# A change to a kernel

A Trainium2 kernel in raw Bass for eight cores. Each change is traced through the code before it is run; then its result is given, and at the end why.

## The inputs

From the reference program:

~~~python
D_MODEL = 1024
BATCH = 1
SEQ = 256
DEPTH = 1
ATTN_HEADS = 8
ATTN_HEAD_DIM = 64
ATTN_W = ATTN_HEADS * ATTN_HEAD_DIM
ROT_DIM = ATTN_HEAD_DIM // 4
ROPE_THETA = 500000.0
MOBA_BLOCK = 256
MOBA_TOPK = 3
MOBA_Q_CHUNK = 32
MLSTM_HEADS = 4
MLSTM_HEAD_DIM = 128
MLSTM_W = MLSTM_HEADS * MLSTM_HEAD_DIM
MLSTM_CHUNK = 64
CONV_WIDTH = 4
PEER_HEADS = 8
PEER_N_KEYS = 128
PEER_N_EXPERTS = PEER_N_KEYS * PEER_N_KEYS
PEER_KEY_DIM = 256
PEER_HALF = PEER_KEY_DIM // 2
PEER_TOPK = 16
PEER_TOKEN_CHUNK = 128
EPS = 1e-6
IN_SPLITS = (ATTN_W, ATTN_W, ATTN_W, MLSTM_W, MLSTM_W, MLSTM_W, MLSTM_W,
             MLSTM_HEADS, MLSTM_HEADS, D_MODEL, D_MODEL)
IN_COLS = sum(IN_SPLITS)
kernel_name = "hybrid_moba_mlstm_peer_block"
_drawn_inputs = setup_inputs
def setup_inputs(seed: int = 0) -> dict:
    key = jax.random.key(seed)
    ks = jax.random.split(key, 24)
    D = D_MODEL
    nrm = lambda k, shape, s: jax.random.normal(k, shape, jnp.float32) * s
    gain = lambda k, shape: 1.0 + 0.02 * jax.random.normal(k, shape, jnp.float32)
    return {
        "x": nrm(ks[0], (BATCH, SEQ, D), 1.0),
        "mix_norm_w": gain(ks[1], (D,)),
        "w_in": nrm(ks[2], (D, IN_COLS), D ** -0.5),
        "q_norm_w": gain(ks[3], (ATTN_HEAD_DIM,)),
        "k_norm_w": gain(ks[4], (ATTN_HEAD_DIM,)),
        "conv_w": nrm(ks[5], (CONV_WIDTH, 2 * MLSTM_W), CONV_WIDTH ** -0.5),
        "conv_b": nrm(ks[6], (2 * MLSTM_W,), 0.01),
        "igate_b": nrm(ks[7], (MLSTM_HEADS,), 0.1),
        "fgate_b": 3.0 + jax.random.uniform(ks[8], (MLSTM_HEADS,), jnp.float32, 0.0, 3.0),
        "mlstm_norm_w": gain(ks[9], (MLSTM_W,)),
        "w_attn_branch": nrm(ks[10], (ATTN_W, D), ATTN_W ** -0.5),
        "w_mlstm_branch": nrm(ks[11], (MLSTM_W, D), MLSTM_W ** -0.5),
        "merge_b": nrm(ks[12], (2, D), 0.01),
        "w_out": nrm(ks[13], (D, D), D ** -0.5),
        "ffn_norm_w": gain(ks[14], (D,)),
        "peer_w_query": nrm(ks[15], (D, PEER_HEADS * PEER_KEY_DIM), D ** -0.5),
        "peer_keys_1": nrm(ks[16], (PEER_HEADS, PEER_N_KEYS, PEER_HALF), PEER_HALF ** -0.5),
        "peer_keys_2": nrm(ks[17], (PEER_HEADS, PEER_N_KEYS, PEER_HALF), PEER_HALF ** -0.5),
        "peer_w_down": nrm(ks[18], (PEER_N_EXPERTS, D), D ** -0.5),
        "peer_w_up": nrm(ks[19], (PEER_N_EXPERTS, D), 0.5),
    }
def setup_inputs(seed=0):
    import zlib
    import numpy as np
    out = dict(_drawn_inputs(seed))
    spreads = {}
    factors = {'q_norm_w': 5.434,
     'k_norm_w': 4.594,
     'conv_b': 3.701,
     'igate_b': 64.0,
     'mlstm_norm_w': 2.921,
     'merge_b': 6.482}
    for name, (base, spread) in spreads.items():
        noise = np.random.default_rng([zlib.crc32(name.encode()), seed]).standard_normal(out[name].shape)
        drawn = base * np.exp(spread * noise) if base else spread * noise
        out[name] = __import__('jax').numpy.asarray(drawn.astype(out[name].dtype))
    for name, factor in factors.items():
        out[name] = (out[name] * factor).astype(out[name].dtype)
    return out
~~~

## The kernel

This version passes the check below. Parts that the changes do not touch are left out, as marked.

~~~python
from contextlib import ExitStack
import numpy as np
import concourse.bass as bass
from concourse import mybir
CORES = 8
T, D = 256, 1024
OWN = T // CORES
FIRST = T - OWN
TT, KD = T // 128, D // 128
AH, AD = 8, 64
MH, MD = 4, 128
PAIRS = AH // 2
ROT = AD // 4
CONV = 4
HALO = 2 * OWN
PH, NK, TOPK = 8, 128, 16
GROUPS, GH = 2, PH // 2
EPS = 1e-6
BIG = 1e30
LOWEST = -3.4028234663852886e38
COL = {}
_at = 0
for _n, _w in (("aq", 512), ("ak", 512), ("av", 512), ("mq", 512), ("mk", 512), ("mv", 512),
               ("mo", 512), ("mi", MH), ("mf", MH), ("ga", D), ("gm", D)):
    COL[_n] = _at
    _at += _w
CHUNKS = [("mk", 0), ("mq", 0), ("mv", 0), ("ak", 0), ("aq", 0), ("av", 0), ("mo", 0), ("ga", 0), ("ga", 1),
          ("gm", 0), ("gm", 1), ("wab", 0), ("wmb", 0), ("wo", 0), ("wo", 1),
          ("wq", 0), ("wq", 1), ("wq", 2), ("wq", 3)]
KV = ("mk", "mv", "ak", "av")
BRANCH = ("wab", "wmb")
INDEX = {_c: _i for _i, _c in enumerate(CHUNKS)}
KV_ORDER = [_c for _c in CHUNKS if _c[0] in KV]
OWN_ORDER = [_c for _c in CHUNKS if _c[0] not in KV]
CE = 4096
UE = CE // 2
UNIT_COLS = UE // KD
BLOCKS = {_n: 2 if _n in BRANCH or _n == "mq" else 1 for _n, _ in OWN_ORDER}
RING = 6
POOL_LO = 704
EXPERT = 2 * D
GRING = RING * CE // EXPERT
GATHERS = GROUPS * TOPK
VEC = {}
_at = 0
for _n, _w in (("mixw", KD), ("ffw", KD), ("cw", CONV * 2 * MH), ("cb", 2 * MH), ("mnw", MH), ("mb", 2 * KD),
               ("qnw", 1), ("knw", 1)):
    VEC[_n] = _at
    _at += _w
NVEC = _at
CON = {}
_at = 0
for _n, _w in (("tri", TT * OWN), ("sel", OWN), ("iota", TOPK)):
    CON[_n] = (_at, _w)
    _at += _w
NCON = _at
LAST = GATHERS - 3
COLS = D // GH
PIECES = [("down", LAST + k, 0, D) for k in range(3)] + [("up", LAST + k, D, D) for k in range(2)]
PIECES += [("col%d" % j, GATHERS - 1, D + COLS * j, COLS) for j in range(GH)]
SPREADS = 3
FILL = {LAST - 3: (512,), LAST - 2: (512, 512), LAST - 1: (512,) * 5, LAST: (256,)}
GF = 32
GHALF = 64
MISC = {_n: _i for _i, _n in enumerate(("r", "krot0", "krot1", "kss", "qss", "qrot", "gb", "S0", "S1", "ST",
                                        "num", "PT", "PV", "hss", "x2ss", "sc0", "sc1"))}
ROOTS = {"r": 2, "kss": 3, "qss": 4, "hss": 5, "x2ss": 6}
def build(nc, a, out):
    f32, f32r, u32 = mybir.dt.float32, mybir.dt.float32r, mybir.dt.uint32
    ALU, ACT, AXX = mybir.AluOpType, mybir.ActivationFunctionType, mybir.AxisListType.X
    keep = ExitStack()
    sems = {}
    def S(name):
        if name not in sems:
            sems[name] = keep.enter_context(nc.semaphore(name))
        return sems[name]
    def sb(name, shape, dt=f32):
        return keep.enter_context(nc.sbuf_tensor(name, shape, dt))
    class Link:
        def __init__(self, eng, name):
            self.eng, self.sem, self.n = eng, S(name), 0
        def mark(self, ins):
            self.n += 1
            ins.then_inc(self.sem, 1)
        def settle(self):
            self.eng.wait_ge(self.sem, self.n)
        def __call__(self, ins):
            self.mark(ins)
            self.settle()
    with keep:
# ... lines 91 to 113 left out
        rcol = sb("rcol", [128, 2 * TT])
        hbuf = sb("hbuf", [128, KD * HALO])
        xown = sb("xown", [128, KD, OWN])
        nat = sb("nat", [128, 2, 2 * 128])
# ... lines 118 to 122 left out
        arow = sb("arow", [128, 4, 2])
        aT = sb("aT", [128, PAIRS, OWN])
        hm = sb("hm", [128, 3, MH * OWN])
        mos = sb("mos", [128, MH * OWN])
        gate = sb("gate", [128, 2 * KD, OWN])
        yT = sb("yT", [128, 2, KD, OWN])
        rb2 = sb("rb2", [128, OWN])
        kv = keep.enter_context(nc.psum_tensor("kv", [128, 4, 512], f32))
        own = keep.enter_context(nc.psum_tensor("own", [128, 2, 512], f32))
        misc = keep.enter_context(nc.psum_tensor("misc", [128, 2, 512], f32))
# ... lines 133 to 148 left out
        result = nat[:].rearrange("p i n -> p (i n)")[:, 0:D // GH]
        acc = kv[:, 0, 0:D // GH]
# ... lines 151 to 158 left out
        pq = va[:, 0, :].rearrange("p (k t) -> p k t", t=OWN)
        cosw, rotw = mkbuf[:, 3 * T:4 * T], hm[:, 0, :]
        pscale = ksq[:, 0:2 * T]
        sel4 = gate[0:MH].rearrange("p k t -> p (k t)").rearrange("p (h n) -> p h n", h=MH)
        con4 = yT[0:MH].rearrange("p i k t -> p i (k t)")
        grow = mkbuf[0:MH, 0:3 * T].rearrange("p (i t) -> p i t", i=3)
        hown = hbuf[:].rearrange("p (k t) -> p k t", k=KD)
        h2 = hbuf[:, 0:KD * OWN].rearrange("p (k t) -> p k t", k=KD)
        x2sq, x2 = yT[:, 1], gate[:, 0:KD, :]
        rI, rLF, rTMP = range(3)
        rG, rNM, rT = rI, rLF, rTMP
# ... lines 170 to 179 left out
        total = vmf[:, 480:482]
        last_rows = vmf[:, 482:482 + len(PIECES)].bitcast(u32)
        spread = vmf[:, 512:512 + SPREADS * OWN].rearrange("p (i t) -> p i t", i=SPREADS)
        def const(name):
            at, w = CON[name]
            return con[:, at:at + w]
        def vcol(name, i=0, n=1):
            return vec[:, VEC[name] + i:VEC[name] + i + n]
        def bank(name):
            return misc[:, MISC[name] % 2, :]
        def own_place(o):
            return kv[:, 1, :] if o % 3 == 2 else own[:, o % 3, :]
        def raw_unit(u):
            n = INDEX[KV_ORDER[u // 2]]
            return ring[:, n % RING, UE * (u % 2):UE * (u % 2) + UE]
        def by_pair(ap):
            return ap.rearrange("p (h t) -> p h t", h=4)
        blk = keep.enter_context(nc.Block())
        @blk.sync
        def _(sp):
            def chunk(n):
                if n >= RING:
                    old = CHUNKS[n - RING]
                    if old[0] in KV:
                        u = 2 * KV_ORDER.index(old) + 2
                        sp.wait_ge(S("lo_dve"), u)
                        sp.wait_ge(S("lo_pool"), u)
                    else:
                        sp.wait_ge(S("own_done"), OWN_ORDER.index(old) + 1)
                for i in range(2):
                    sp.dma_start(ring[:, n % RING, UE * i:UE * i + UE], a["weights"][n, i]).then_inc(
                        S("raw%d_%d" % (n % RING, i)), 16)
            sp.dma_start(pack[:], a["pack"]).then_inc(S("pack_loaded"), 16)
            sp.dma_start(xT[:], a["xT"]).then_inc(S("x_loaded"), 16)
            for n in range(3):
                chunk(n)
            sp.dma_start(gbias[:], a["gbias"]).then_inc(S("gates_loaded"), 16)
            sp.dma_start(con4, a["con4"]).then_inc(S("gates_loaded"), 16)
            sp.dma_start(sel4, a["sel4"]).then_inc(S("gates_loaded"), 16)
            sp.dma_start(smask[0:OWN], a["smask"]).then_inc(S("con_loaded"), 16)
            sp.wait_ge(S("angles_blank"), 2)
            for i in range(2):
                sp.dma_start(angles[AD * i:AD * i + ROT], a["angles"]).then_inc(S("con_loaded"), 16)
            for n in range(3, len(CHUNKS)):
                if CHUNKS[n] == ("wq", 2):
                    sp.wait_ge(S("st_done"), 1)
                    sp.dma_start(mkbuf[:, 0:2 * PH * NK], a["keysT"]).then_inc(S("keys_loaded"), 16)
                chunk(n)
            sp.wait_ge(S("result"), 1)
            sp.dma_start(out[0:64], result[0:64]).then_inc(S("stored0"), 16)
            sp.wait_ge(S("result"), 2)
            sp.dma_start(out[64:128], result[64:128]).then_inc(S("stored1"), 16)
            sp.wait_ge(S("stored0"), 16)
            sp.wait_ge(S("stored1"), 16)
        @blk.gpsimd
        def _(pool):
            P = nc.gpsimd
            link = Link(pool, "pool_link")
            def lo(u):
                pool.wait_ge(S("w_hi"), u + 1)
                if u >= 2:
                    pool.wait_ge(S("unit_done"), u - 1)
                P.tensor_tensor(wlo[:, u % 2, 0:POOL_LO], raw_unit(u)[:, 0:POOL_LO], whi[:, u % 2, 0:POOL_LO].bitcast(f32),
                                ALU.subtract).then_inc(S("lo_pool"), 1)
            P.memset(eps[:], EPS).then_inc(S("eps_ready"), 1)
            P.memset(meanD[:], 1.0 / D).then_inc(S("ones_ready"), 1)
            P.memset(ones[:], 1.0).then_inc(S("ones_ready"), 1)
            P.memset(meanM[:], 1.0 / MD).then_inc(S("ones_ready"), 1)
            for i, blank in enumerate((1.0, 0.0)):
                P.memset(angles[:, i, :], blank).then_inc(S("angles_blank"), 1)
            P.memset(upk[:, :, 0:CONV - 1], 0.0).then_inc(S("pad_ready"), 1)
            lo(0)
            pool.wait_ge(S("x_squared"), 1)
            for n in (4, 2, 1):
                link(P.tensor_tensor(sq[:, 0:n], sq[:, 0:n], sq[:, n:2 * n], ALU.add))
            pool.sem_inc(S("x_sq_summed"), 1)
            lo(1)
            lo(2)
            lo(3)
            lo(4)
            pool.wait_ge(S("k_sigmoid"), 1)
            P.tensor_tensor(cvk, cvk, sgk, ALU.mult).then_inc(S("k_silu"), 1)
            pool.wait_ge(S("q_sigmoid"), 1)
            P.tensor_tensor(cvq[:], cvq[:], sgq[:], ALU.mult).then_inc(S("q_silu"), 1)
            for u in (5, 6, 7):
                lo(u)
            pool.wait_ge(S("rotary_weighted"), 2)
            pool.wait_ge(S("kv_taken"), 6)
            P.tensor_tensor(by_pair(kc), by_pair(kn), cosw.unsqueeze(1).broadcast_to([128, PAIRS, T]),
                            ALU.mult).then_inc(S("k_cos"), 1)
            pool.wait_ge(S("h2_ready"), 2)
            pool.wait_ge(S("r2_ready"), 1)
            r2 = rb2[:].unsqueeze(1).broadcast_to([128, KD, OWN])
            for j in range(GH):
                P.tensor_tensor(h2rep[:, :, j, :], h2, r2, ALU.mult).then_inc(S("h2_repeated"), 1)
            for i in range(GATHERS):
                grp, k = divmod(i, TOPK)
                slot = (i + EXPERT_SLOT0) % GRING
                if i % 8 == 0:
                    pool.wait_ge(S("experts_ready"), i // 8 + 1)
                if i == 0:
                    pool.wait_ge(S("own_done"), len(OWN_ORDER) - 2)
                if i == RING * 2 - 4:
                    pool.wait_ge(S("own_done"), len(OWN_ORDER))
                if i >= GRING:
                    pool.wait_ge(S("up_done"), i - GRING + 1)
                if i < LAST:
                    P.indirect_dma_start(gring[:, slot, :], None, a["experts"],
                                         bass.IndirectOffsetOnAxis(ap=expert[:, grp, k:k + 1], axis=0)).then_inc(S("row%d" % slot), 16)
            for col, (name, i, at, n) in enumerate(PIECES):
                P.indirect_dma_start(gring[:, (i + EXPERT_SLOT0) % GRING, at:at + n], None, a["experts"].rearrange("n (b d) -> (n b) d", d=n),
                                     bass.IndirectOffsetOnAxis(ap=last_rows[:, col:col + 1], axis=0)).then_inc(S("%s_of%d" % (name, i)), 16)
        @blk.scalar
        def _(act):
            A = nc.scalar.activation
            def root(name, dst, src):
                act.wait_ge(S("misc_full"), MISC[name] + 1)
                A(dst, src, ACT.Sqrt, bias=eps[0:dst.shape[0], :]).then_inc(S("root"), 1)
            def hi(u):
                n = INDEX[KV_ORDER[u // 2]]
                act.wait_ge(S("raw%d_%d" % (n % RING, u % 2)), 16 * (n // RING + 1))
                if u >= 2:
                    act.wait_ge(S("unit_done"), u - 1)
                    act.wait_ge(S("lo_dve"), u - 1)
                    act.wait_ge(S("lo_pool"), u - 1)
                A(whi[:, u % 2, :], raw_unit(u), ACT.Copy).then_inc(S("w_hi"), 1)
            def to_turn(name, j=0):
                o = OWN_ORDER.index((name, j))
                act.wait_ge(S("own_done"), o + 1)
                if o >= 2:
                    act.wait_ge(S("turned"), o - 1)
                n = 128 * BLOCKS[name]
                A(nat[:, o % 2, 0:n], own_place(o)[:, 0:n], ACT.Copy).then_inc(S("to_turn"), 1)
            act.wait_ge(S("eps_ready"), 1)
            A(rb2[:, 0:1], eps[:], ACT.Sqrt)
            for k in range(KD):
                act.wait_ge(S("x_weighted"), k + 1)
                A(xhi[:, k, :], xw[:, k, :], ACT.Copy).then_inc(S("x_hi"), 1)
            act.wait_ge(S("raw0_0"), 16)
            for i in range(2):
                half = slice(UE // 2 * i, UE // 2 * i + UE // 2)
                A(whi[:, 0, half], raw_unit(0)[:, half], ACT.Copy).then_inc(S("w_hi0"), 1)
            act.wait_ge(S("w_hi0"), 2)
            act.sem_inc(S("w_hi"), 1)
            act.wait_ge(S("x_loaded"), 16)
            A(scr[:], xTf, ACT.Square).then_inc(S("x_squared"), 1)
            hi(1)
# ... lines 327 to 329 left out
            hi(3)
            to_turn("mq")
            hi(4)
            act.wait_ge(S("k_conv"), 1)
            act.wait_ge(S("r_ready"), 1)
            A(sgk, cvk, ACT.Sigmoid).then_inc(S("k_sigmoid"), 1)
            hi(5)
            act.wait_ge(S("q_conv"), 1)
            A(sgq[:], cvq[:], ACT.Sigmoid).then_inc(S("q_sigmoid"), 1)
            hi(6)
            act.wait_ge(S("gates_read"), 1)
            A(grow[:, rTMP, :], grow[:, rTMP, :], ACT.Exp, scale=-1.0).then_inc(S("f_exp"), 1)
            act.wait_ge(S("f_exp"), 1)
            A(grow[:, rTMP, :], grow[:, rTMP, :], ACT.Ln, bias=1.0).then_inc(S("f_ln"), 1)
            hi(7)
            act.wait_ge(S("kv_taken"), 6)
            act.wait_ge(S("k_silu"), 1)
            A(ksq, kn, ACT.Square).then_inc(S("k_squared"), 1)
            to_turn("aq")
            act.wait_ge(S("own_taken"), OWN_ORDER.index(("aq", 0)) + 1)
            A(qn[:, 1, :], qn[:, 0, :], ACT.Square).then_inc(S("q_squared"), 1)
            act.wait_ge(S("con_loaded"), 48)
            for j in range(1, PAIRS):
                A(smask[OWN * j:OWN * j + OWN], smask[0:OWN], ACT.Copy).then_inc(S("mask_ready"), 1)
            root("kss", pscale, bank("kss"))
            root("qss", qn[:, 2, :], bank("qss")[:, 0:PAIRS * OWN])
            to_turn("mo")
            act.wait_ge(S("decay_sum"), 1)
            A(decay, decay, ACT.Exp).then_inc(S("decay_exp"), 1)
            A(floor, floor, ACT.Exp).then_inc(S("decay_exp"), 1)
            to_turn("ga", 0)
            act.wait_ge(S("s_max"), 1)
            for i in range(2):
                A(p[:, i, :], p[:, i, :], ACT.Exp, bias=arow[:, 1, i:i + 1], scale=AD ** -0.5,
# ... lines 364 to 366 left out
            A(rb2[:, 0:1], eps[:], ACT.Sqrt)
            to_turn("gm", 1)
            root("hss", hm[:, 0, :], bank("hss")[:, 0:MH * OWN])
            act.wait_ge(S("own_taken"), OWN_ORDER.index(("mo", 0)) + 1)
            A(mos[:], mos[:], ACT.Sigmoid).then_inc(S("mo_sigmoid"), 1)
            to_turn("wab")
            for i, name in enumerate(("ga", "gm")):
                act.wait_ge(S("own_taken"), OWN_ORDER.index((name, 1)) + 1)
                gg = gate[:, KD * i:KD * i + KD, :]
                A(gg, gg, ACT.Sigmoid).then_inc(S("gate_sigmoid"), 1)
            A(rb2[:, 0:1], eps[:], ACT.Sqrt)
            to_turn("wmb")
            to_turn("wo", 0)
            to_turn("wo", 1)
            root("x2ss", rb2[:], bank("x2ss")[:, 0:OWN])
            to_turn("wq", 0)
            to_turn("wq", 1)
            act.wait_ge(S("xrep_full"), 1)
            A(xrep, xrp.rearrange("p b n -> p (b n)"), ACT.Copy).then_inc(S("xrep_ready"), 1)
            to_turn("wq", 2)
            to_turn("wq", 3)
            for grp in range(GROUPS):
                act.wait_ge(S("top_ready"), grp + 1)
                A(g[:, grp, :], g[:, grp, :], ACT.Exp, accum_out=total[:, grp:grp + 1]).then_inc(S("g_exp"), 1)
            for i in range(GATHERS):
                act.wait_ge(S("dot"), i + 1)
                A(acted[:, i:i + 1], dots[:, i:i + 1], ACT.Gelu).then_inc(S("gelu"), 1)
        @blk.vector
        def _(dve):
            V = nc.vector
            link = Link(dve, "dve_link")
            def lo(u):
                dve.wait_ge(S("w_hi"), u + 1)
                if u >= 2:
                    dve.wait_ge(S("unit_done"), u - 1)
                V.tensor_tensor(wlo[:, u % 2, POOL_LO:], raw_unit(u)[:, POOL_LO:], whi[:, u % 2, POOL_LO:].bitcast(f32),
                                ALU.subtract).then_inc(S("lo_dve"), 1)
            def full(name):
                dve.wait_ge(S("misc_full"), MISC[name] + 1)
                return bank(name)
            def free(ins):
                ins.then_inc(S("misc_free"), 1)
            def took(ins):
                ins.then_inc(S("own_taken"), 1)
            def own_bank(name, j=0, cols=4 * OWN):
                o = OWN_ORDER.index((name, j))
                dve.wait_ge(S("turned"), o + 1)
                return own_place(o)[:, 256:256 + cols]
            def evac_kv(u):
                dve.wait_ge(S("unit_done"), u + 1)
                src = kv[:, 2 * (u % 2):2 * (u % 2) + 2, 0:T]
                name, half = KV_ORDER[u // 2][0], u % 2
                if name in ("mk", "ak"):
                    dst = upk[:, 2 * half:2 * half + 2, CONV - 1:] if name == "mk" else by_pair(kn)[:, 2 * half:2 * half + 2, :]
                    V.tensor_tensor(dst, src, rb[:].unsqueeze(1).broadcast_to([128, 2, T]), ALU.mult).then_inc(S("kv_taken"), 1)
                else:
                    dst = (vm if name == "mv" else va)[:, :, UNIT_COLS * half:UNIT_COLS * half + UNIT_COLS]
                    link.mark(V.tensor_scalar(dst[:, 0, :], src[:, 0, :], rcol[:, 0:1], None, ALU.mult))
                    V.tensor_scalar(dst[:, 1, :], src[:, 1, :], rcol[:, 2:3], None, ALU.mult).then_inc(S("kv_taken"), 1)
            for i in range(2):
                for j in range(2):
                    V.memset(headmean[AD * i:AD * i + AD, AD * j:AD * j + AD], 1.0 / AD if i == j else 0.0).then_inc(S("headmean_ready"), 1)
            for table in (ident, rot):
                V.memset(table[:], 0.0).then_inc(S("tables_blank"), 1)
# ... lines 431 to 441 left out
            link.mark(V.reciprocal(rcol[:], rcol[:]))
            link(V.reciprocal(rb[:, T - HALO:], rb[:, T - HALO:]))
            V.tensor_tensor(hown, xw[:, :, T - HALO:], rb[:, T - HALO:].unsqueeze(1).broadcast_to([128, KD, HALO]),
                            ALU.mult).then_inc(S("hown_ready"), 1)
            free(V.reciprocal(rb[:, 0:T - HALO], rb[:, 0:T - HALO]))
            dve.wait_ge(S("misc_free"), 1)
            dve.sem_inc(S("r_ready"), 1)
# ... lines 449 to 452 left out
            dve.wait_ge(S("tables_blank"), 2)
            for j in range(GH):
                at = slice(OWN * j, OWN * j + OWN)
                V.tensor_copy(ident[at, at], const("sel")[at]).then_inc(S("ident_ready"), 1)
            dve.wait_ge(S("ident_ready"), GH)
            half = ROT // 2
            ident2, rot2 = (m[:].rearrange("p (i n) -> p i n", i=2) for m in (ident, rot))
            link.mark(V.tensor_scalar(rot2[:, :, 0:half], ident2[:, :, half:ROT], -1.0, None, ALU.mult))
            link(V.tensor_copy(rot2[:, :, half:ROT], ident2[:, :, 0:half]))
            V.tensor_scalar(rotw, rot[:], vcol("knw"), None, ALU.mult).then_inc(S("rotary_weighted"), 1)
            dve.wait_ge(S("pad_ready"), 1)
            dve.wait_ge(S("kv_taken"), 2)
            for tap in range(CONV):
                for h in range(MH):
                    src = upk[:, h, tap:tap + T]
                    w = vcol("cw", 2 * MH * tap + MH + h)
                    if tap == 0:
                        ins = V.tensor_scalar(cvk[:, h, :], src, w, vcol("cb", MH + h), ALU.mult, ALU.add)
                    else:
                        ins = V.scalar_tensor_tensor(out=cvk[:, h, :], in0=src, scalar=w, in1=cvk[:, h, :], op0=ALU.mult, op1=ALU.add)
                    link.mark(ins)
                link.settle()
            dve.sem_inc(S("k_conv"), 1)
            V.tensor_scalar(cosw, angles[:, 0, :], vcol("knw"), None, ALU.mult).then_inc(S("rotary_weighted"), 1)
            lo(4)
            evac_kv(2)
            evac_kv(3)
            src = own_bank("mq", cols=MH * HALO).rearrange("p (i h t) -> p i h t", i=2, h=MH)
            link(V.tensor_copy(upq[:, :, 0:CONV], src[:, 0, :, OWN - CONV:]))
            took(V.tensor_copy(upq[:, :, CONV:], src[:, 1]))
            dve.wait_ge(S("own_taken"), 1)
            wide = [128, MH, OWN]
            for tap in range(CONV):
                src = upq[:, :, tap + 1:tap + 1 + OWN]
                w = vcol("cw", 2 * MH * tap, MH).unsqueeze(2).broadcast_to(wide)
                if tap == 0:
                    link(V.tensor_tensor(cvq[:], src, w, ALU.mult))
                    link(V.tensor_tensor(cvq[:], cvq[:], vcol("cb", 0, MH).unsqueeze(2).broadcast_to(wide), ALU.add))
                else:
                    link(V.tensor_tensor(tq[:], src, w, ALU.mult))
                    link(V.tensor_tensor(cvq[:], cvq[:], tq[:], ALU.add))
            dve.sem_inc(S("q_conv"), 1)
            lo(5)
            dve.wait_ge(S("gates_loaded"), 48)
            dve.wait_ge(S("gates_full"), 1)
            src = own[:, 1, :]
            for r, at in ((rI, 0), (rLF, GF)):
                link.mark(V.tensor_copy(grow[:, r, :], src[at:at + MH, 0:T]))
            link.settle()
            for r, at in ((rI, GHALF), (rLF, GHALF + GF)):
                link.mark(V.tensor_tensor(grow[:, r, :], grow[:, r, :], src[at:at + MH, 0:T], ALU.add))
            link.settle()
            for r in (rI, rLF):
                link.mark(V.tensor_tensor(grow[:, r, :], grow[:, r, :], rb[0:MH, :], ALU.mult))
            link.settle()
# ... lines 508 to 514 left out
            lo(7)
            took(V.tensor_copy(qn[:, 0, :], own_bank("aq")))
            for i in range(2):
                free(V.tensor_tensor(by_pair(kr)[:, 2 * i:2 * i + 2, :], full("krot%d" % i).rearrange("p (h t) -> p h t", h=2),
# ... lines 519 to 551 left out
            V.tensor_tensor(qn[:, 3, :], qn[:, 1, :], qn[:, 2, :], ALU.add).then_inc(S("q_ready"), 1)
            src = full("gb")
            link.mark(V.tensor_copy(gcol[:], src[:, 0:TT * MH].rearrange("p (t h) -> p t h", t=TT)))
            rows = src[:, 8:8 + 2 * MH * OWN].rearrange("p (h i t) -> p i h t", h=MH, i=2)
            link.mark(V.tensor_copy(by_pair(floor), rows[:, 1]))
            for i in range(TT):
# ... lines 558 to 571 left out
            def take_gate(name, j):
                at = (0 if name == "ga" else KD) + 4 * j
                took(V.tensor_tensor(gate[:, at:at + 4, :], by_pair(own_bank(name, j)),
                                     vcol("mb", at, 4).unsqueeze(2).broadcast_to([128, 4, OWN]), ALU.add))
# ... lines 576 to 596 left out
            dve.wait_ge(S("misc_free"), MISC["num"] + 1)
            V.tensor_tensor(hm[:, 2, :], hm[:, 1, :], hm[:, 1, :], ALU.mult).then_inc(S("hm_squared"), 1)
            free(V.tensor_copy(pT.rearrange("p a b q -> p (a b q)"), full("PT")))
            take_gate("gm", 0)
# ... lines 601 to 618 left out
            dve.wait_ge(S("own_taken"), OWN_ORDER.index(("wmb", 0)) + 1)
            V.tensor_tensor(yT[:, 0], yT[:, 0], yT[:, 1], ALU.add).then_inc(S("y_ready"), 1)
            ffw = vcol("ffw", 0, KD).unsqueeze(2).broadcast_to([128, KD, OWN])
            for j in range(2):
                half = slice(4 * j, 4 * j + 4)
                took(V.tensor_tensor(x2[:, half, :], by_pair(own_bank("wo", j)), xown[:, half, :], ALU.add))
                dve.wait_ge(S("own_taken"), OWN_ORDER.index(("wo", j)) + 1)
                V.tensor_tensor(h2[:, half, :], x2[:, half, :], ffw[:, half, :], ALU.mult).then_inc(S("h2_ready"), 1)
            link(V.tensor_tensor(x2sq, x2, x2, ALU.mult))
            V.tensor_reduce(rb2[:], x2sq.rearrange("p k t -> p t k"), AXX, ALU.add).then_inc(S("x2_squared"), 1)
# ... lines 629 to 632 left out
            def take_queries(j):
                took(V.tensor_tensor(pq[:, 4 * j:4 * j + 4, :], by_pair(own_bank("wq", j)),
                                     rb2[:].unsqueeze(1).broadcast_to([128, 4, OWN]), ALU.mult))
            EIGHT = TOPK // 2
            def decode(grp, r, side):
# ... lines 638 to 644 left out
                link(V.tensor_tensor(hits, rank[:, 0, :, eight].unsqueeze(3).broadcast_to(shape),
                                     const("iota")[:, 0:side].unsqueeze(1).unsqueeze(1).broadcast_to(shape), ALU.is_equal))
                link(V.tensor_tensor(hits, hits, rank[:, 1, :, 0:side].unsqueeze(2).broadcast_to(shape), ALU.mult))
                link(V.tensor_reduce(picked[:, :, eight], hits, AXX, ALU.add))
                ins = V.scalar_tensor_tensor(out=expert[:, grp, eight], in0=picked[:, 0, eight], scalar=float(NK), in1=picked[:, 1, eight],
                                             op0=ALU.mult, op1=ALU.add)
                if (grp, r) == (GROUPS - 1, 1):
                    link(ins)
                    for col, (name, i, at, n) in enumerate(PIECES):
                        k = i % TOPK
                        link.mark(V.tensor_scalar(last_rows[:, col:col + 1], expert[:, grp, k:k + 1], (EXPERT // n).bit_length() - 1, at // n,
                                                  ALU.logical_shift_left, ALU.bitwise_or))
                    link.settle()
                    dve.sem_inc(S("experts_ready"), 1)
                else:
                    ins.then_inc(S("experts_ready"), 1)
            def sums(grp, side):
                shape = [128, side, side]
                all_pairs = cand[:, grp, 0:side * side]
                link(V.tensor_tensor(all_pairs.rearrange("p (i j) -> p i j", i=side), val[:, grp, 0, 0:side].unsqueeze(2).broadcast_to(shape),
                                     val[:, grp, 1, 0:side].unsqueeze(1).broadcast_to(shape), ALU.add))
                return all_pairs
            def eight_best(grp, r):
                eight = slice(EIGHT * r, EIGHT * r + EIGHT)
                for b in range(2):
                    link.mark(V.max(val[:, grp, b, eight], score[:, grp, b, :]))
                link.settle()
                for b in range(2):
                    link.mark(V.max_index(key[:, grp, b, eight], val[:, grp, b, eight], score[:, grp, b, :]))
                link.settle()
# ... lines 675 to 692 left out
            def gates(grp):
                dve.wait_ge(S("g_exp"), grp + 1)
                link(V.reciprocal(total[:, grp:grp + 1], total[:, grp:grp + 1]))
                link(V.tensor_scalar(g[:, grp], g[:, grp], total[:, grp:grp + 1], None, ALU.mult))
            take_queries(0)
            take_queries(1)
            choose(0)
            take_queries(2)
            take_queries(3)
            choose(1)
            gates(0)
            gates(1)
            def weigh(i):
                grp, k = divmod(i, TOPK)
                dve.wait_ge(S("gelu"), i + 1)
                if i >= SPREADS:
                    dve.wait_ge(S("up_done"), i - SPREADS + 1)
                V.tensor_scalar(spread[:, i % SPREADS, :], const("sel"), acted[:, i:i + 1], g[:, grp, k:k + 1], ALU.mult, ALU.mult).then_inc(S("spread"), 1)
            dve.wait_ge(S("xrep_ready"), 1)
            for i in range(GATHERS):
                slot = (i + EXPERT_SLOT0) % GRING
                if i < LAST:
                    dve.wait_ge(S("row%d" % slot), 16 * (i // GRING + 1))
                else:
                    dve.wait_ge(S("down_of%d" % i), 16)
                down = gring[:, slot, 0:D]
                V.scalar_tensor_tensor(out=down, in0=down, scalar=1.0, in1=xrep, op0=ALU.mult, op1=ALU.mult,
                                       accum_out=dots[:, i:i + 1]).then_inc(S("dot"), 1)
                weigh(i)
            for half in range(2):
                rows = slice(64 * half, 64 * half + 64)
                dve.wait_ge(S("half_done"), half + 1)
                V.tensor_copy(result[rows], acc[rows]).then_inc(S("result"), 1)
        @blk.tensor
        def _(pe):
            mm = nc.tensor.matmul
            def use(name):
                if MISC[name] >= 2:
                    pe.wait_ge(S("misc_free"), MISC[name] - 1)
                return bank(name)
            def filled(ins):
                ins.then_inc(S("misc_full"), 1)
            def unit_products(u, pairs):
                name = KV_ORDER[u // 2][0]
                parts = {"w": (whi, wlo), "x": (xhi, xlo)}
                for i in range(2):
                    at = slice(128 * i, 128 * i + 128)
                    dst = kv[:, 2 * (u % 2) + i, 0:T]
                    for wl, xl in pairs:
                        w, x = parts["w"][wl][:, u % 2, :].rearrange("p (k n) -> p k n", k=KD), parts["x"][xl]
                        if u == 0 and i == 0 and xl == 1:
                            pe.wait_ge(S("x_lo"), KD)
                        for k in range(KD):
                            if u == 0 and i == 0 and (wl, xl) == (0, 0):
                                pe.wait_ge(S("x_hi"), k + 1)
                                pe.wait_ge(S("w_hi0"), 1 + k // (KD // 2))
                            f = dict(start=k == 0 and (wl, xl) == (0, 0), stop=k == KD - 1 and wl == 1)
                            if name in ("mk", "ak"):
                                last = mm(dst, w[:, k, at], x[:, k, :], **f)
                            else:
                                last = mm(dst, x[:, k, at], w[:, k, :], **f)
                return last
            def unit_high(u):
                if u >= 2:
                    pe.wait_ge(S("kv_taken"), u - 1)
                if u:
                    pe.wait_ge(S("w_hi"), u + 1)
                unit_products(u, ((0, 0), (0, 1)))
            def unit_low(u):
                pe.wait_ge(S("lo_dve"), u + 1)
                pe.wait_ge(S("lo_pool"), u + 1)
                unit_products(u, ((1, 0),)).then_inc(S("unit_done"), 1)
            def unit(u):
                unit_high(u)
                unit_low(u)
            def own_chunk(name, j=0):
                o, n = OWN_ORDER.index((name, j)), INDEX[name, j]
                for i in range(2):
                    pe.wait_ge(S("raw%d_%d" % (n % RING, i)), 16 * (n // RING + 1))
                if o == 2:
                    pe.wait_ge(S("kv_taken"), 7)
                if o >= 3:
                    pe.wait_ge(S("own_taken"), o - 2)
                slices = 4 if name in BRANCH else KD
                w = ring[:, n % RING, :].rearrange("p (k b j c) -> p k j b c", k=slices, j=GH, c=128)
                for k in range(slices):
                    if name == "wab":
                        acts = [aT[:, k, :]]
                    elif name == "wmb":
                        acts = [hm[:, 1, OWN * k:OWN * k + OWN]]
                    elif name == "wo":
                        acts = [yT[:, 0, k, :]]
                    elif name == "wq":
                        acts = [h2[:, k, :]]
                    elif name == "mq":
                        acts = [hown[:, k, 0:OWN], hown[:, k, OWN:]]
                    else:
                        acts = [hown[:, k, OWN:]]
                    for i, x in enumerate(acts):
                        at = slice(128 * i, 128 * i + 128 * w.shape[3])
                        for t in range(GH):
                            last = mm(own_place(o)[OWN * t:OWN * t + OWN, at], x, w[:, k, t], start=k == 0 and i == 0, stop=k == slices - 1 and i == len(acts) - 1)
                last.then_inc(S("own_done"), 1)
            def turn(name, j=0):
                o = OWN_ORDER.index((name, j))
                pe.wait_ge(S("to_turn"), o + 1)
                for b in range(BLOCKS[name]):
                    last = nc.tensor.transpose(own_place(o)[:, 256 + 128 * b:384 + 128 * b], nat[:, o % 2, 128 * b:128 * b + 128], ident[:])
                last.then_inc(S("turned"), 1)
            pe.wait_ge(S("pack_loaded"), 16)
            dst = own[:, 1, :]
            for k in range(KD // 2):
                for half in range(2):
                    pe.wait_ge(S("x_weighted"), k + 1 + KD // 2 * half)
                    for i, at in enumerate((GHALF * half, GHALF * half + GF)):
                        kk = k + KD // 2 * half
                        last = mm(dst[at:at + MH, 0:T], gw[:, kk, MH * i:MH * i + MH], xw[:, kk, :], start=k == 0, stop=k == KD // 2 - 1)
            last.then_inc(S("gates_full"), 1)
            unit_high(0)
            unit_low(0)
            unit_high(1)
            pe.wait_ge(S("ones_ready"), 3)
            pe.wait_ge(S("x_sq_summed"), 1)
            dst = use("r")
            mm(dst[:, 0:T], meanD[:], sq[:, 0, :], start=True, stop=True)
            for i in range(TT):
                last = mm(dst[:, T + 2 * i:T + 2 * i + 2], sq[:, 0, 128 * i:128 * i + 128], meanD[:, 0:2], start=True, stop=True)
            filled(last)
            unit_low(1)
            pe.wait_ge(S("hown_ready"), 1)
            own_chunk("mq")
            unit(2)
            pe.wait_ge(S("ident_ready"), GH)
            turn("mq")
            for u in (3, 4, 5):
                unit(u)
# ... lines 829 to 832 left out
            for i in range(2):
                filled(mm(use("krot%d" % i), rotw, kn[:, 512 * i:512 * i + 512], start=True, stop=True))
            turn("aq")
            unit(6)
# ... lines 837 to 839 left out
            for i in range(2):
                head = headmean[:, AD * i:AD * i + OWN]
                for j in range(PAIRS):
                    last = mm(dst[OWN * j:OWN * j + OWN, T * i:T * i + T], head, ksq[:, T * j:T * j + T], start=True, stop=True)
            filled(last)
            pe.wait_ge(S("q_squared"), 1)
            filled(mm(use("qss")[:, 0:PAIRS * OWN], headmean[:], qn[:, 1, :], start=True, stop=True))
            unit(7)
            own_chunk("mo")
            pe.wait_ge(S("q_normed"), 1)
            filled(mm(use("qrot")[:, 0:PAIRS * OWN], rot[:], qn[:, 0, :], start=True, stop=True))
            pe.wait_ge(S("gate_rows"), 1)
            dst = use("gb")
            for i in range(TT):
                mm(dst[:, MH * i:MH * i + MH], grow[:, rG, 128 * i:128 * i + 128], ident[0:MH, 0:MH], start=True, stop=True)
            for h in range(MH):
                last = mm(dst[:, 8 + 2 * OWN * h:8 + 2 * OWN * (h + 1)].rearrange("p (i t) -> p i t", i=2), sel4[:, h, :],
                          grow[:, rNM:rT + 1, FIRST:], start=True, stop=True)
            filled(last)
# ... lines 859 to 862 left out
            for i in range(2):
                dst = use("S%d" % i)
                rows = slice(AD * i, AD * i + AD)
                for j in range(PAIRS):
                    last = mm(dst[OWN * j:OWN * j + OWN, 0:T], qn[rows, 3, OWN * j:OWN * j + OWN], kT[rows, T * j:T * j + T], start=True, stop=True)
                filled(last)
            own_chunk("ga", 1)
# ... lines 870 to 922 left out
            def scores(grp):
                pe.wait_ge(S("keys_loaded"), 16)
                pe.wait_ge(S("own_taken"), OWN_ORDER.index(("wq", 2 * grp + 1)) + 1)
                dst = use("sc%d" % grp)
                for b in range(2):
                    for j in range(GH):
                        h = GH * grp + j
                        last = mm(dst[OWN * j:OWN * j + OWN, NK * b:NK * b + NK], pq[:, 2 * h + b, :], keysT[:, b, h, :], start=True, stop=True)
                filled(last)
# ... lines 932 to 941 left out
            scores(0)
            pe.wait_ge(S("h2_repeated"), GH)
            for k in range(KD):
                last = mm(xrp[:, k // 4, 128 * (k % 4):128 * (k % 4) + 128], h2rep[:, k].rearrange("p r t -> p (r t)"), ident[:],
# ... lines 946 to 953 left out
            for i in range(GATHERS):
# ... lines 955 to 960 left out
                for j in range(GH):
# ... lines 962 to 965 left out
                    if i == GATHERS - 1 and j % 2:
                        last.then_inc(S("half_done"), 1)
                if i < GATHERS - 1:
                    last.then_inc(S("up_done"), 1)
# ... lines 970 to 972 left out
def shape_constants(core):
# ... lines 974 to 981 left out
    con = {
        "tri": mask.T.reshape(TT, 128, OWN).transpose(1, 0, 2).reshape(128, TT * OWN),
        "sel": np.tile(np.eye(OWN, dtype=np.float32), (GH, 1)),
        "iota": np.tile(np.arange(TOPK, dtype=np.float32), (128, 1)),
# ... lines 986 to 992 left out
def kernel(**inputs):
# ... lines 994 to 996 left out
    def columns(name, j):
        if name in KV or name in ("mq", "aq", "mo", "ga", "gm"):
            at = COL[name] + 512 * j
            return a["w_in"][:, at:at + 512]
        if name in BRANCH:
            return a["w_attn_branch" if name == "wab" else "w_mlstm_branch"]
        return a["w_out" if name == "wo" else "peer_w_query"][:, 512 * j:512 * j + 512]
    def chunk(name, j):
        w = columns(name, j)
        w = w.reshape(-1, 128, w.shape[1]).transpose(1, 0, 2)
        if name in KV:
            w = w.reshape(128, KD, 2, UNIT_COLS).transpose(0, 2, 1, 3)
        return w.reshape(128, 2, UE).transpose(1, 0, 2)
    def rows(v):
        return v.reshape(-1, 128).T
    gw = a["w_in"][:, COL["mi"]:COL["mi"] + 2 * MH].reshape(KD, 128, 2 * MH).transpose(1, 0, 2).reshape(128, 2 * MH * KD)
    vec = {"mixw": rows(a["mix_norm_w"]), "ffw": rows(a["ffn_norm_w"]), "cw": rows(a["conv_w"].reshape(-1)), "cb": rows(a["conv_b"]),
           "mnw": rows(a["mlstm_norm_w"]), "mb": rows(a["merge_b"].reshape(-1)),
           "qnw": np.tile(a["q_norm_w"], 2)[:, None], "knw": np.tile(a["k_norm_w"], 2)[:, None]}
# ... lines 1016 to 1030 left out
    aps = {n: nc.dram_tensor("in_" + n, v.shape, mybir.dt.from_np(v.dtype), kind="ExternalInput").ap() for n, v in maps[0].items()}
    out = nc.dram_tensor("out", (GH * OWN, D // GH), mybir.dt.float32, kind="ExternalOutput").ap()
# ... lines 1033 to 1037 left out
~~~

## The check

Each version is built for the chip and then run in the instruction-level simulator with its race detector on. The run must end, and the outputs must be finite and agree with the reference within bounds. A version can fail by a data race, a semaphore race, a deadlock, NaN or inf, wrong values, a read of memory that it has not written, or a refusal by the build. The simulator fills memory that was never written with NaN and refuses most reads of bytes that still belong to an earlier tile. The race detector takes semaphore waits and drains, with what follows from them, as order. Queue order serves between TensorE's matmuls and transposes, except in the row-tile case below; on another engine it does not order a compute instruction's write after an earlier compute instruction's read, whatever the distance. It also counts as data races, when nothing orders them, two engines on one PSUM bank and 32-partition quadrant, reads included; two matmuls from different row tiles of one tiling mode into one bank and quadrant; and two Pool instructions in which different Q7 cores both read or both write the same 16 partitions, the cores being counted from each operand's start partition. A wait on an engine's compute instruction covers its earlier compute instructions. Most reads of SBUF or PSUM bytes last written under another tensor's name are refused, padding included.

## Change 1, to the kernel above

~~~diff
--- before.py
+++ after.py
@@ -60,6 +60,7 @@
 PIECES += [("col%d" % j, GATHERS - 1, D + COLS * j, COLS) for j in range(GH)]
 SPREADS = 3
 FILL = {LAST - 3: (512,), LAST - 2: (512, 512), LAST - 1: (512,) * 5, LAST: (256,)}
+SHARE = 144
 GF = 32
 GHALF = 64
 MISC = {_n: _i for _i, _n in enumerate(("r", "krot0", "krot1", "kss", "qss", "qrot", "gb", "S0", "S1", "ST",
@@ -225,9 +226,9 @@
                     sp.wait_ge(S("st_done"), 1)
                     sp.dma_start(mkbuf[:, 0:2 * PH * NK], a["keysT"]).then_inc(S("keys_loaded"), 16)
                 chunk(n)
-            sp.wait_ge(S("result"), 1)
+            sp.wait_ge(S("result0"), 1)
             sp.dma_start(out[0:64], result[0:64]).then_inc(S("stored0"), 16)
-            sp.wait_ge(S("result"), 2)
+            sp.wait_ge(S("result1"), 2)
             sp.dma_start(out[64:128], result[64:128]).then_inc(S("stored1"), 16)
             sp.wait_ge(S("stored0"), 16)
             sp.wait_ge(S("stored1"), 16)
@@ -391,6 +392,8 @@
             for i in range(GATHERS):
                 act.wait_ge(S("dot"), i + 1)
                 A(acted[:, i:i + 1], dots[:, i:i + 1], ACT.Gelu).then_inc(S("gelu"), 1)
+            act.wait_ge(S("half_done"), 2)
+            A(result[64:128, SHARE:], acc[64:128, SHARE:], ACT.Copy).then_inc(S("result1"), 1)
         @blk.vector
         def _(dve):
             V = nc.vector
@@ -477,7 +480,7 @@
             lo(4)
             evac_kv(2)
             evac_kv(3)
-            src = own_bank("mq", cols=MH * HALO).rearrange("p (i h t) -> p i h t", i=2, h=MH)
+            src = own_bank("mq", cols=MH * HALO).rearrange("p (h i t) -> p i h t", i=2, h=MH)
             link(V.tensor_copy(upq[:, :, 0:CONV], src[:, 0, :, OWN - CONV:]))
             took(V.tensor_copy(upq[:, :, CONV:], src[:, 1]))
             dve.wait_ge(S("own_taken"), 1)
@@ -719,10 +722,10 @@
                 V.scalar_tensor_tensor(out=down, in0=down, scalar=1.0, in1=xrep, op0=ALU.mult, op1=ALU.mult,
                                        accum_out=dots[:, i:i + 1]).then_inc(S("dot"), 1)
                 weigh(i)
-            for half in range(2):
-                rows = slice(64 * half, 64 * half + 64)
-                dve.wait_ge(S("half_done"), half + 1)
-                V.tensor_copy(result[rows], acc[rows]).then_inc(S("result"), 1)
+            dve.wait_ge(S("half_done"), 1)
+            V.tensor_copy(result[0:64], acc[0:64]).then_inc(S("result0"), 1)
+            dve.wait_ge(S("half_done"), 2)
+            V.tensor_copy(result[64:128, 0:SHARE], acc[64:128, 0:SHARE]).then_inc(S("result1"), 1)
         @blk.tensor
         def _(pe):
             mm = nc.tensor.matmul
@@ -777,21 +780,21 @@
                 w = ring[:, n % RING, :].rearrange("p (k b j c) -> p k j b c", k=slices, j=GH, c=128)
                 for k in range(slices):
                     if name == "wab":
-                        acts = [aT[:, k, :]]
+                        x = aT[:, k, :]
                     elif name == "wmb":
-                        acts = [hm[:, 1, OWN * k:OWN * k + OWN]]
+                        x = hm[:, 1, OWN * k:OWN * k + OWN]
                     elif name == "wo":
-                        acts = [yT[:, 0, k, :]]
+                        x = yT[:, 0, k, :]
                     elif name == "wq":
-                        acts = [h2[:, k, :]]
+                        x = h2[:, k, :]
                     elif name == "mq":
-                        acts = [hown[:, k, 0:OWN], hown[:, k, OWN:]]
+                        x = hown[:, k, :]
                     else:
-                        acts = [hown[:, k, OWN:]]
-                    for i, x in enumerate(acts):
-                        at = slice(128 * i, 128 * i + 128 * w.shape[3])
-                        for t in range(GH):
-                            last = mm(own_place(o)[OWN * t:OWN * t + OWN, at], x, w[:, k, t], start=k == 0 and i == 0, stop=k == slices - 1 and i == len(acts) - 1)
+                        x = hown[:, k, OWN:]
+                    rows, groups = (HALO, GH // 2) if name == "mq" else (OWN, GH)
+                    for t in range(GH):
+                        u, at = t % groups, 128 * (t // groups)
+                        last = mm(own_place(o)[rows * u:rows * u + rows, at:at + 128 * w.shape[3]], x, w[:, k, t], start=k == 0 and t < groups, stop=k == slices - 1 and t >= GH - groups)
                 last.then_inc(S("own_done"), 1)
             def turn(name, j=0):
                 o = OWN_ORDER.index((name, j))
~~~

### Trace

1. The diff by hunk.
 - New constant `SHARE = 144`.
 - SyncE: `wait_ge(S("result"), 1)` and `wait_ge(S("result"), 2)` become `result0` at 1 and `result1` at 2. Two new semaphores replace one.
 - ScalarE: after the Gelu loop, a wait on `half_done` at 2 and a Copy of `acc[64:128, SHARE:]` into `result[64:128, SHARE:]`, incrementing `result1`.
 - VectorE, `mq` evacuation: the view of the turned bank changes from `p (i h t)` to `p (h i t)`.
 - VectorE, tail: the loop over halves becomes two copies. The first covers rows 0:64 and all columns (`result0`), the second rows 64:128 and columns 0:144 (`result1`).
 - TensorE `own_chunk`: `acts` becomes a single `x`. For `mq` the stationary operand has 64 columns, with output rows `64*u`, columns `128*(t // groups)` and new start and stop flags.

2. `own_chunk` shapes for `mq`. `slices` is 8, so the view `p (k b j c)` of 4096 columns has b = 4096/(8·4·128) = 1, and `w.shape[3]` is 1. `x = hown[:, k, :]` is [128, 64], since `HALO = 2 * OWN` = 64. `rows, groups` is (64, 2). The trips are:
 - t=0: rows 0:64, columns 0:128.
 - t=1: rows 64:128, columns 0:128.
 - t=2: rows 0:64, columns 128:256.
 - t=3: rows 64:128, columns 128:256.

 Each output is [64, 128], matching 64 stationary columns and 128 moving ones. The starts 0 and 64 are among the column tile positions the Trainium skill's TensorE page allows. Contraction stays at 128 partitions, so no second row tile arises.

3. Are the accumulate bits right for `mq`? `start=k == 0 and t < groups` sets the flag at t=0 and t=1 of k=0. By the Trainium skill's PSUM page, such a matmul clears the whole 2 KiB bank on the quadrants it writes. So t=0 clears quadrants 0 and 1, and t=1 clears quadrants 2 and 3. At k=0, t=2 then finds columns 128:256 of quadrants 0 and 1 clear and overwrites them; t=3 does the same on quadrants 2 and 3. A middle trip, k=3, has no flag and adds everywhere. At k=7, `stop` is set for t=2 and t=3, as `t >= GH - groups` is t >= 2. Every column sums eight products and none is wiped, since no later start lands in the bank within the chunk.

4. The flags for the other chunks. `groups` is 4 and `rows` is 32, so u = t, at = 0, `start` is k == 0 for all four t and `stop` is k at its last value for all four. Width is `128 * w.shape[3]`: 256 for `wab` and `wmb` (4 slices, b = 2), 128 otherwise. The old lines with one entry in `acts` gave the same rows, columns and flags.

5. Does the new bank layout agree with the evacuation? Head t and halo token n (0..63) sit in row 64·(t%2)+n of block t//2. `to_turn` copies 128·`BLOCKS["mq"]` = 256 columns over 128 partitions, all written by step 2. `turn` places block b at column 256+128b, so head t, token n lands at 256+128·(t//2)+64·(t%2)+n = 256+64t+n. With n = 32i+τ that is the order (h, i, t), which is exactly the new `rearrange`. `hown[:, k, 0:32]` holds the earlier tokens, so i = 0 is the halo and `src[:, 0, :, OWN - CONV:]` still takes its last four tokens. Example: h=3, i=1, τ=31 gives 256+255 = 511, the end of the bank. The two halves of the change match.

6. Semaphores at the tail. `result0` gets one increment, from the VectorE copy of rows 0:64, and SyncE waits for 1. `result1` gets one from ScalarE and one from VectorE, and SyncE waits for 2, the total. Could that wait be met with one copy missing? No: each engine increments once, so 2 needs both. The old name `result` has no other printed wait; it survives as the name of the SBUF view only.

7. Destinations and neighbours. `result` is `nat[:].rearrange("p i n -> p (i n)")[:, 0:256]`. ScalarE writes columns 144:256 of partitions 64:128 and VectorE columns 0:144: disjoint bytes, both fp32 SBUF. Together with rows 0:64 they cover [128, 256]. The output of each half is stored after its own semaphore. Earlier readers of `nat` are the TensorE turns, which precede the products that raise `half_done`. ScalarE's preceding instruction is the last Gelu, on `acted` and `dots`; it does not touch `result`. A Copy from PSUM on ScalarE is legal.

8. PSUM sources at the tail. `acc = kv[:, 0, 0:D // GH]`, so it is columns 0:256 of one bank, 1 KiB of 2 KiB. The last trip increments `half_done` at j = 1 and at j = 3.
 - VectorE's first copy reads quadrants 0 and 1 once `half_done` is 1, while TensorE may still write quadrants 2 and 3 for j = 2, 3. Different quadrants may be accessed together, so that closes as in the old loop.
 - VectorE's second copy: `dve.wait_ge(S("half_done"), 2)`, then a read of `acc[64:128, 0:SHARE]`: bank 0 of `kv`, quadrants 2 and 3.
 - ScalarE's copy: `act.wait_ge(S("half_done"), 2)`, then a read of `acc[64:128, SHARE:]`: the same bank, quadrants 2 and 3.

9. Does anything order these two reads? Candidates:
 - `half_done` at 2 releases both at once; it orders each after TensorE only.
 - `result1` is incremented by both and waited on by SyncE alone.
 - The `dot`/`gelu` chain: ScalarE's last Gelu waits on `dot` 32, and VectorE's last `weigh` waits on `gelu` 32. Both lie before the copies; neither engine waits afterwards for the other's copy.

 No line closes it. Split columns do not help: one 2 KiB bank holds bytes 0:576 and 576:1024. The PSUM page says a ScalarE read with a VectorE read on one bank and quadrant collides even at disjoint columns, giving an error and mostly wrong data. The check names this too: two engines on one PSUM bank and 32-partition quadrant, reads included.

10. Reachability. Nothing traced in steps 2 to 7 stops the kernel earlier: shapes are legal, values agree and every wait has its increments. The lines left out between the last products' loop and `half_done` do not matter, since `acc` and both waits are printed. The pair runs after the same release on every schedule, VectorE being delayed at most by its first copy, which orders nothing.

11. Weighing. The `mq` rework is consistent from matmul to evacuation, and the split of semaphores is sound. The shared evacuation of rows 64:128 puts ScalarE and VectorE unordered on `kv` bank 0, quadrants 2 and 3. The expected first failure is a data race reported as a PSUM bank conflict between ScalarE's Copy and VectorE's second `tensor_copy`.

Verdict before the run: it fails with a data race (chance of passing: 4 in 100).

### Result

The version failed with a data race.

~~~text
PsumBankConflict: PSUM bank conflict (core 0): Activation READ(kv) and the earlier DVE READ(kv) both use PSUM bank 0, partitions 64-95, and nothing orders them: the earlier instruction is DVE instruction #301 and engine Activation is only synchronized with DVE instructions through #299.
Prior Instruction I-1128 : DVE TensorCopy wait:S[half_done]>=2 out=[dt.float32@nat_set+32768:[[512, 64], [1, 144]]] in=[dt.float32@kv_set+131072:[[2048, 64], [1, 144]]]  update:S[result1]++1
Current Instruction I-533 : ACT Activation wait:S[half_done]>=2 out=[dt.float32@nat_set+32912:[[512, 64], [1, 112]]] in=[dt.float32@kv_set+131216:[[2048, 64], [1, 112]], 0, 1, 0] func=ActivationFunctionType.Copy  update:S[result1]++1
~~~

## Why change 1 failed

Another version passed the same check. Against the failing version:

~~~diff
--- before.py
+++ after.py
@@ -59,8 +59,7 @@
 PIECES = [("down", LAST + k, 0, D) for k in range(3)] + [("up", LAST + k, D, D) for k in range(2)]
 PIECES += [("col%d" % j, GATHERS - 1, D + COLS * j, COLS) for j in range(GH)]
 SPREADS = 3
-FILL = {LAST - 3: (512,), LAST - 2: (512, 512), LAST - 1: (512,) * 5, LAST: (256,)}
-SHARE = 144
+FILL = {LAST - 3: (512,), LAST - 2: (512, 512), LAST - 1: (512,) * 5}
 GF = 32
 GHALF = 64
 MISC = {_n: _i for _i, _n in enumerate(("r", "krot0", "krot1", "kss", "qss", "qrot", "gb", "S0", "S1", "ST",
@@ -228,7 +227,7 @@
                 chunk(n)
             sp.wait_ge(S("result0"), 1)
             sp.dma_start(out[0:64], result[0:64]).then_inc(S("stored0"), 16)
-            sp.wait_ge(S("result1"), 2)
+            sp.wait_ge(S("result1"), 1)
             sp.dma_start(out[64:128], result[64:128]).then_inc(S("stored1"), 16)
             sp.wait_ge(S("stored0"), 16)
             sp.wait_ge(S("stored1"), 16)
@@ -392,8 +391,8 @@
             for i in range(GATHERS):
                 act.wait_ge(S("dot"), i + 1)
                 A(acted[:, i:i + 1], dots[:, i:i + 1], ACT.Gelu).then_inc(S("gelu"), 1)
-            act.wait_ge(S("half_done"), 2)
-            A(result[64:128, SHARE:], acc[64:128, SHARE:], ACT.Copy).then_inc(S("result1"), 1)
+            act.wait_ge(S("half_done"), 1)
+            A(result[0:64], acc[0:64], ACT.Copy).then_inc(S("result0"), 1)
         @blk.vector
         def _(dve):
             V = nc.vector
@@ -722,10 +721,8 @@
                 V.scalar_tensor_tensor(out=down, in0=down, scalar=1.0, in1=xrep, op0=ALU.mult, op1=ALU.mult,
                                        accum_out=dots[:, i:i + 1]).then_inc(S("dot"), 1)
                 weigh(i)
-            dve.wait_ge(S("half_done"), 1)
-            V.tensor_copy(result[0:64], acc[0:64]).then_inc(S("result0"), 1)
             dve.wait_ge(S("half_done"), 2)
-            V.tensor_copy(result[64:128, 0:SHARE], acc[64:128, 0:SHARE]).then_inc(S("result1"), 1)
+            V.tensor_copy(result[64:128], acc[64:128]).then_inc(S("result1"), 1)
         @blk.tensor
         def _(pe):
             mm = nc.tensor.matmul
~~~

The split of the last copy put two engines on one PSUM region. `acc = kv[:, 0, 0:D // GH]` is columns 0:256 of one 2 KiB bank. ScalarE's `A(result[64:128, SHARE:], acc[64:128, SHARE:], ACT.Copy)` and VectorE's `V.tensor_copy(result[64:128, 0:SHARE], acc[64:128, 0:SHARE])` both start on `half_done` at 2, which orders each after TensorE's products and what TensorE had waited for, not after the other copy. `result1` is waited on by SyncE alone. The message says Activation is synchronized with VectorE through #299, while the read is #301. Counting back over the printed lines, #300 is VectorE's first copy and #299 its last `weigh`, which is later than the last `dot`; the order up to it must come through TensorE and `half_done`, by a wait among the lines left out. Disjoint columns (0:144 and 144:256) do not help, because the rule goes by bank and 32-partition quadrant, reads included. The check's text, the message and the Trainium skill's PSUM page all state this.

The repair gives ScalarE rows 0:64 and VectorE rows 64:128, whole width, one increment on each semaphore, and `result1` at 1. The two reads then use different quadrants of the bank, which the skill page measured as clean. This cures the fault. The diff also drops the `LAST` entry of `FILL`, which takes no part in the two reported reads. The passing kernel before the change had VectorE alone copy both halves.

A chip can be harmed when the two reads overlap in time: the page measured ScalarE and VectorE reads colliding in one bank and quadrant, with the error raised and mostly wrong data. This kernel was not run on a chip.

The trace in hindsight. The forecast was right. Step 9 decided it: it listed each possible order between the two reads and found none, and step 8 had placed both in bank 0, quadrants 2 and 3. The message names the same pair, partitions 64-95 being quadrant 2. The byte ranges recount correctly: 144 columns end at byte 576, 256 at 1024. One phrase of step 9 is false: `half_done` at 2 does not order ScalarE's copy after TensorE only, since the message has it synchronized with VectorE through #299, the last `weigh`. That order stops short of both VectorE copies, so the step's conclusion stands. Step 10 passed over unseen lines around the last products, and step 8 took the two `half_done` increments from printed lines inside that partly omitted loop; the message confirms the wait at 2 on both engines. The `mq` rework of steps 2 to 5 is kept in the passing version, so its flags and the `p (h i t)` view pass the check.

To carry over. When the evacuation of a PSUM bank is divided between ScalarE and VectorE, check that their parts lie in different 32-partition quadrants or banks, or that a wait orders one after the other; a split by columns, even of reads, leaves a conflict.
